# A change to a kernel

A Trainium2 kernel in raw Bass. Each change is traced through the code before it is run; then its result is given, and at the end why.

## The inputs

From the reference program:

~~~python
D_MODEL = 2048
BATCH = 1
SEQ = 256
DEPTH = 2
N_MIXERS = 4
HEAD_DIM = 128
N_HEADS = D_MODEL // HEAD_DIM
N_KV_HEADS = 4
GROUP = N_HEADS // N_KV_HEADS
INNER = N_HEADS * HEAD_DIM
KV_WIDTH = N_KV_HEADS * HEAD_DIM
IDX_HEADS = 16
IDX_DIM = 64
DSA_TOPK = 256
MOBA_BLOCK = 256
MOBA_TOPK = 3
RET_HEADS = 8
RET_QK_DIM = D_MODEL // RET_HEADS
RET_V_DIM = 2 * RET_QK_DIM
RET_INNER = RET_HEADS * RET_V_DIM
RET_CHUNK = 128
Q_BLOCK = 128
ROPE_THETA = 10000.0
EPS = 1e-6
NEG = -1e30
A_WIDTHS = (INNER, KV_WIDTH, KV_WIDTH, INNER, IDX_HEADS * IDX_DIM, IDX_DIM, IDX_HEADS)
B_WIDTHS = (INNER, KV_WIDTH, KV_WIDTH, INNER)
C_WIDTHS = (RET_HEADS * RET_QK_DIM, RET_HEADS * RET_QK_DIM, RET_INNER, RET_INNER)
D_WIDTHS = (INNER, INNER, INNER, INNER, N_HEADS)
DEPTH_2 = 1
NSA_HEADS = 8
NSA_KV_HEADS = 2
NSA_GROUP = NSA_HEADS // NSA_KV_HEADS
NSA_DIM = NSA_HEADS * HEAD_DIM
NSA_KV_DIM = NSA_KV_HEADS * HEAD_DIM
CMP_BLOCK = 32
CMP_STRIDE = 16
SEL_BLOCK = 64
SEL_TOPK = 16
def setup_inputs(seed=0):
    out = dict(first_inputs(seed))
    for name, value in second_inputs(seed + 1).items():
        if name != "x":
            out[name + "_2"] = value
    return out
def setup_inputs(seed=0):
    import zlib
    import numpy as np
    out = dict(_drawn_inputs(seed))
    spreads = {}
    factors = {'a_norm': 2.769,
     'a_q_norm': 8.0,
     'a_k_norm': 8.0,
     'b_norm': 8.0,
     'b_q_norm': 8.0,
     'b_k_norm': 8.0,
     'norm1_w_2': 17.15,
     'dn_norm_w_2': 60.224,
     'cmp_pe_k_2': 200.0,
     'cmp_pe_v_2': 200.0,
     'norm2_w_2': 31.648,
     'norm_f_w_2': 21.952,
     'cmp_w1_k_2': 14.158,
     'cmp_w2_k_2': 14.779,
     'cmp_w1_v_2': 4.279,
     'cmp_w2_v_2': 3.425}
    for name, (base, spread) in spreads.items():
        noise = np.random.default_rng([zlib.crc32(name.encode()), seed]).standard_normal(out[name].shape)
        drawn = base * np.exp(spread * noise) if base else spread * noise
        out[name] = __import__('jax').numpy.asarray(drawn.astype(out[name].dtype))
    for name, factor in factors.items():
        out[name] = (out[name] * factor).astype(out[name].dtype)
    return out
~~~

## The kernel

This version passes the check below. Parts that the changes do not touch are left out, as marked.

~~~python
# ... lines 1 to 5 stand in the diff
F32 = mybir.dt.float32
F32R = mybir.dt.float32r
ALU = mybir.AluOpType
ACT = mybir.ActivationFunctionType
AX = mybir.AxisListType
P = 128
T = 256
TB = T // P
D = 2048
CH = 512
QK = 4
HK = 2
NC_D = D // CH
# ... lines 19 to 21 left out
KEEP = min(256, T // 4)
EPS = 1e-6
NEG = -1e30
REMOVED = -3e38
N2 = 8
NC2 = (T - 32) // 16 + 1
DH = 8
# ... lines 29 to 34 stand in the diff
PADC = 32
INDEX_COL = 5120
Q_COL, KV_COL, GATE_COL = 0, N2 * HD, N2 * HD + 6 * 2 * HD
DN_COL = GATE_COL + 3 * N2
Z_COL = DN_COL + 3 * DH * HD
AB_COL = Z_COL + DH * HD
MERGE_COL = AB_COL + 2 * DH
# ... lines 42 to 87 left out
class Signals:
# ... lines 89 to 97 left out
    def did(self, name, *key, by=1):
        sem, line = self.sem(name), SEMAPHORE_OF.get(name, name)
        self.count[line] += by
        assert (name,) + key not in self.value, (name, key)
        self.value[(name,) + key] = self.count[line]
        return sem, by
    def at(self, name, *key):
        sem = self.sem(name)
        if self.told is None:
            return sem, 1
        return sem, self.told[(name,) + key]
Chunk = namedtuple("Chunk", "name first quads parts width row0 k0 xs fresh taker tiles")
def weight_plan():
    chunks, at = [], 0
    def add(name, parts, taker, quads=4, row0=0, k0=0, xs="X", fresh=None, tiles=QK):
        nonlocal at
        chunks.append(Chunk(name, at, quads, parts, sum(p[2] for p in parts), row0, k0, xs, fresh, taker, tiles))
# ... lines 115 to 158 left out
def side_plan(chunks):
    by = {c.name: c for c in chunks}
# ... lines 161 to 163 left out
    first = lambda n: 4 * by[n].first
    after = lambda n: 4 * (by[n].first + by[n].quads)
# ... lines 166 to 187 left out
    for before, l in (("a", "b"), ("b", "c"), ("c", "d")):
# ... lines 189 to 235 left out
def tiles_of(buffer, ch, half):
    mine = buffer[:, half * HK:(half + 1) * HK, :]
    if ch.tiles == QK:
        return mine[:, :, 0:ch.width]
    n = ch.tiles // 2
    return mine.rearrange("p k n -> p (k n)")[:, 0:n * ch.width].rearrange("p (k n) -> p k n", k=n)
def sides_of(tasks, starts, visit, live):
    for name, *args in starts.get(visit, ()):
        if name in tasks:
            live.append(tasks[name](*args))
    for g in list(live):
        if next(g, "over") == "over":
            live.remove(g)
def memory(nc, ctx):
    M = Names()
    sb = lambda name, shape, dt=F32: ctx.enter_context(nc.sbuf_tensor(name, shape, dt))[tuple(slice(0, n) for n in shape)]
    M.X = sb("X", [P, TB, D])
    XH, XL = sb("XH", [P, D // P, T], F32R), sb("XL", [P, D // P, T], F32R)
    M.W = [sb(f"W{i}", [P, QK, CH]) for i in range(4)]
    M.WH = [sb(f"WH{i}", [P, QK, CH], F32R) for i in range(2)]
    M.WL = [sb(f"WL{i}", [P, QK, CH], F32R) for i in range(2)]
    bank = lambda name: ctx.enter_context(nc.psum_tensor(name, [P, CH], F32))
    M.ACC = [bank(f"ACC{t}") for t in range(TB)]
    M.TP = [bank(f"TP{i}") for i in range(2)]
    M.banks = ctx.enter_context(nc.psum_tensor("SCPV", [P, 4, CH], F32))[:, :, :]
    M.SC, M.PV = [M.banks[:, i, :] for i in range(2)], [M.banks[:, 2 + i, :] for i in range(2)]
    M.consts = sb("consts", [P, CONST_COLS])
    c = lambda n: M.consts[:, CONST_AT[n][0]:CONST_AT[n][1]]
    by_block = lambda n: c(n).rearrange("p (t w) -> p t w", t=TB)
    M.ident, M.causal = c("identity"), c("causal")
    M.cos, M.sin, M.cos_i, M.sin_i = by_block("cos"), by_block("sin"), by_block("cos_index"), by_block("sin_index")
    M.gains = sb("gains", [P, 4, D // P])
    M.ss, M.rs = sb("sums_of_squares", [P, 5, NC_D, TB]), sb("reciprocal_roots", [P, 5, TB])
    M.sq8, M.NM, M.SUM = sb("head_squares", [P, 16]), sb("maxima", [P, GRP, TB]), sb("denominators", [P, GRP, TB])
    M.rq = [sb(f"query_roots{g}", [P, TB, GRP]) for g in range(2)]
    M.small = sb("small_tables", [P, 8, TB * DH])
    M.NAR = sb("narrow", [P, TB, NAR])
    M.dn_norms, roots = sb("delta_norms", [P, 2, 8]), sb("root_steps", [P, 116])
    M.root_of, M.root_room, n = {}, {}, 0
    for name, size in dict(norm=TB, keys=8, queries=8, dn0=8, dn1=8, dn_out=16).items():
        M.root_of[name], M.root_room[name], n = roots[:, n:n + size], roots[:, n + size:n + 2 * size], n + 2 * size
    early = ExitStack()
    A = early.enter_context(nc.sbuf_tensor("arena", [P, 22720], F32))
# ... lines 279 to 286 left out
    M.G = [cut(1024 * i, TB, CH) for i in range(2)]
    M.QI, M.QIT = cut(0, TB, IH * ID), cut(2048, IH // 2, T)
    M.K, M.KT, M.V, M.Q = cut(4096, TB, CH), cut(5120, NKV, T), cut(6144, TB, CH), cut(7168, TB, D)
    M.TM, M.SQ = cut(11264, 2 * CH), cut(12288, 2 * CH)
    own_att = lambda at: (cut(at, GRP, T), [cut(at + 1024 + 384 * i, 3 * P) for i in range(2)], [cut(at + 1792 + 384 * i, 3 * P) for i in range(2)],
                          [cut(at + 2560 + 384 * i, 3 * P) for i in range(2)])
    M.att = own_att(13312)
    M.REL, M.SCORE, M.MASK = [cut(16640 + 384 * i, 3 * P) for i in range(4)], cut(18176, 3 * P), cut(18560, 3 * P)
    M.NT = {"a.kw": cut(6144, T), "c.nar": cut(12288, T)}
    M.KW, M.KI, M.WI, M.KIT, M.TOP = cut(18944, TB, ID + IH), cut(21200, TB, 2, 2 * ID), cut(19360, TB, IH), cut(21712, 2, T), cut(19648, TB, 8)
    M.tables = cut(19664, 4, TB, HD)
    M.QKG = cut(20688, 2, 2, HD)
    M.YT = [cut(1024 * c, HQ, T) for c in range(3)]
    M.m4 = []
# ... lines 301 to 307 left out
        for n, at in dict(TB=room[11], PB=room[11] + 256, LB=room[16], MB=room[16] + 256, SB=room[10]).items():
            m[n] = cut(at, TB, HQ, BK)
        M.m4.append(m)
    M.dn_squares = cut(9216, TB, DH * HD)
    M.RAW = [cut(9216 + 1024 * c, TB, CH) for c in range(3)]
    M.KV = cut(12288, TB, 6 * 2 * HD)
    M.OD, M.ZG = cut(15360, TB, DH * HD), cut(17408, TB, DH * HD)
    dn = {}
    at = 19456
    for n, size in dict(ones=P, tri=P, lower=P, levels=2 * P, blocks=P, small=6 * BK, conv=24 * 4, dt=DH, alog=DH).items():
        dn[n], at = cut(at, size), at + size
    M.dn, M.dn_consts = dn, cut(19456, 6 * P + 6 * BK)
    M.TM3 = cut(20848, 1024)
    M.MG0, M.MG1 = cut(0, TB, D), cut(9216, TB, D)
    M.HT, M.quarters = [cut(i * HD, HD) for i in range(2)], cut(2 * HD, 2 * NC2)
    M.W1, M.BL = cut(4096, 32, HD), cut(8192, 32, PADC)
    M.att3 = own_att(4096)
    M.BD, M.CP, M.CPT = cut(7424, 2, HQ, HD), cut(8448, TB, P), cut(8704, TB, P)
    M.Q2, M.KC = cut(9216, TB, N2 * HD), cut(11264, 4, T)
    M.ON = cut(17408, TB, N2 * HD)
    M.KS, M.KCT, M.GV4 = cut(19456, 4, T), cut(20480, 2 * PADC), cut(20544, 2 * P)
    M.CW, M.MC, M.NG = cut(21872, 2, HD + 32), cut(22192, TB * HQ * PADC + HQ + TB), cut(22454, HD)
    M.H1, M.GB = [cut(22582 + 30 * j, 2 * NC2) for j in range(2)], cut(22642, 3, TB, N2)
    M.GBS, M.CS = cut(22690, TB, HQ), cut(22698, TB * HQ)
    early.close()
    SG, H = [sb(f"SG{i}", [P, TB, CH]) for i in range(2)], [sb(f"H{i}", [P, TB, CH]) for i in range(2)]
# ... lines 334 to 339 stand in the diff
    nc, M, a, at, did = K.nc, K.M, K.a, K.at, K.did
    sp = nc.sync
    for ch in K.chunks:
        for q in range(ch.quads):
            n = ch.first + q
            if n < NC_D:
                cs = slice(n * CH, (n + 1) * CH)
                sp.dma_start(M.X[:, :, cs], a["x"][0, :, cs].rearrange("(t p) d -> p t d", p=P)).then_inc(*did(f"x_landed{n}", by=16))
            if n >= 4:
                sp.wait_ge(*at("weights_rest", n - 4, 1))
            row = ch.row0 + q * QK * P
            place = 0
            for w, col, width in ch.parts:
                src = a[w][0][row:row + ch.tiles * P, col:col + width].rearrange("(k p) n -> p k n", p=P)
                if ch.tiles != QK:
                    for half in range(2):
                        ks = slice(half * ch.tiles // 2, (half + 1) * ch.tiles // 2)
# ... lines 357 to 369 stand in the diff
    TP, SC, PV, ident = M.TP, M.SC, M.PV, M.ident
    emptied = {}
    def wait_empty(bank):
        if bank in emptied:
            pe.wait_ge(*at(*emptied[bank]))
    def turn(key, c):
        src, ready = K.turned[key]
        if ready(c):
            pe.wait_ge(*at(*ready(c)))
        for j in range(2):
            wait_empty(f"TP{j}")
            for k in range(2):
                for t in range(TB):
                    col = (2 * j + k) * P
                    ins = TR(TP[j][:, (2 * k + t) * P:(2 * k + t + 1) * P], src(c)[:, t, col:col + P], ident)
# ... lines 385 to 387 left out
    def keys(l):
        for _ in range(8):
# ... lines 390 to 409 left out
    def heads_attended(l, g, QT, PT, kt, vt):
        for i in range(GRP + 2):
            if i < GRP:
                b = i % 2
                wait_empty(f"SC{b}")
                MM(SC[b][:, 0:P], QT[:, i, 0:P], kt(0, P), start=True, stop=True)
                MM(SC[b][:, P:3 * P], QT[:, i, P:T], kt(0, T), start=True, stop=True).then_inc(*did("scores_multiplied", l, g, i))
# ... lines 417 to 426 left out
            if i >= 2:
# ... lines 428 to 433 left out
                MM(PV[b][:, HD:2 * HD], PT[b][:, 2 * P:3 * P], vt(1), start=False, stop=True).then_inc(*did("outputs_multiplied", l, g, h))
# ... lines 435 to 439 left out
        return (M.att if l in "ab" else M.att3)[2]
# ... lines 441 to 448 left out
    def index():
# ... lines 450 to 468 left out
        for h in range(IH):
# ... lines 470 to 473 left out
            MM(banks[b][:, P:3 * P], M.QIT[:, h // 2, P:T], M.KIT[:, h % 2, :], start=True, stop=True).then_inc(*did("index_scored", h))
            emptied[name] = ("index_taken", h)
            yield
    def dn_gates():
        for _ in range(5):
# ... lines 479 to 483 left out
        MM(TP[0][:, TB * DH:2 * TB * DH], M.dn["ones"], G, start=True, stop=True).then_inc(*did("dn_summed"))
# ... lines 485 to 497 left out
    def dn_norms(i, s):
        sc, pv, ones = SC[s], PV[s], M.dn["ones"]
        for _ in range(3):
            yield
        wait_empty(f"SC{s}")
# ... lines 503 to 508 left out
        for _ in range(5):
# ... lines 510 to 512 left out
        MM(pv[:, :], ones, K.dn_sq(s, 1), start=True, stop=True).then_inc(*did("dn_norm_rows", i, s))
        emptied[f"PV{s}"] = ("dn_normed", i, s)
        yield
    def dn(i):
# ... lines 517 to 520 left out
        part = lambda n: slice(BK * n, BK * (n + 1))
# ... lines 522 to 656 left out
    def compress(j):
        for _ in range(4):
            yield
        wait_empty(f"SC{j}")
# ... lines 661 to 675 left out
        MM(TP[j][:, 0:2 * NC2], M.HT[j], M.quarters, start=True, stop=True).then_inc(*did("hidden_summed", j))
# ... lines 677 to 702 left out
    def nsa_attend(g):
# ... lines 704 to 710 left out
        for t in range(TB):
            for h in range(HQ):
                c = (t * HQ + h) * PADC
                ins = MM(SC[0][:, c:c + PADC], QT[:, h, t * P:(t + 1) * P], M.KCT[:, g * PADC:(g + 1) * PADC], start=True, stop=True)
        ins.then_inc(*did("compressed_scored", g))
        emptied["SC0"] = ("compressed_masked", g)
        for _ in range(6):
# ... lines 718 to 720 left out
        for t in range(TB):
            ins = TR(TP[0][:, t * P:(t + 1) * P], M.CP[:, t, :], ident)
# ... lines 723 to 727 left out
        for t in range(TB):
            wait_empty(f"PV{t}")
            MM(PV[t][:, :], M.CPT[:, t, :], M.BD[:, g, :, :].rearrange("p h d -> p (h d)"), start=True, stop=True).then_inc(*did("compressed_outputs", g, t))
            emptied[f"PV{t}"] = ("compressed_stored", g, t)
        yield
        for b in (1, 2):
            kind = (3, 5)[b - 1]
            yield from heads_attended("c", (g, b), QT, PT, lambda t0, n: M.KS[:, 2 * (b - 1) + g, t0:t0 + n],
                                      lambda t: M.KV[:, t, kind * 2 * HD + g * HD:kind * 2 * HD + (g + 1) * HD])
# ... lines 737 to 744 stand in the diff
        w = K.width_of[name]
        pe.wait_ge(*at("acc_taken_act", name, 0))
        wait_empty("TP0")
        for t in range(TB):
            ins = TR(TP[0][:, t * w:(t + 1) * w], M.NT[name][0:w, t * P:(t + 1) * P], ident[0:w, 0:w])
        ins.then_inc(*did("narrow_transposed", name))
        emptied["TP0"] = ("narrow_taken", name)
        yield
    tasks["narrow"], tasks["second_turn"] = narrow, second_turn
    live, visit, taken = [], 0, [None] * TB
    for ch in K.chunks:
        hi, lo = M.hi[ch.xs], M.lo[ch.xs]
        if ch.tiles != QK:
            n, out = ch.first, M.ACC[0][0:ch.width, 0:T]
            pe.wait_ge(*at(*taken[0], 0))
# ... lines 760 to 766 stand in the diff
                    MM(out, WH[:, j, :], lo[:, k, :], start=False, stop=False)
                    ins = MM(out, WL[:, j, :], hi[:, k, :], start=False, stop=k == ch.tiles - 1)
                ins.then_inc(*did("multiplied", n, part // 2, part % 2))
                sides_of(tasks, K.starts, visit, live)
# ... lines 771 to 779 stand in the diff
                    pe.wait_ge(*at("turned", ch.fresh, 2 * q + half))
                for t in range(TB):
                    if q == 0 and half == 0 and taken[t]:
                        pe.wait_ge(*at(*taken[t], t))
                    out = M.ACC[t][:, 0:ch.width]
                    for k in range(half * HK, (half + 1) * HK):
                        x = ch.k0 + q * QK + k
                        hx, lx = hi[:, x, t * P:(t + 1) * P], lo[:, x, t * P:(t + 1) * P]
                        MM(out, hx, WH[:, k, 0:ch.width], start=q == 0 and k == 0, stop=False)
                        MM(out, hx, WL[:, k, 0:ch.width], start=False, stop=False)
                        ins = MM(out, lx, WH[:, k, 0:ch.width], start=False, stop=last and k == QK - 1)
                    ins.then_inc(*did("multiplied", n, half, t))
                    sides_of(tasks, K.starts, visit, live)
                    visit += 1
        taken = [("acc_taken_" + ch.taker, ch.name)] * TB
    assert not live
def act_program(K):
    nc, M, a, at, did = K.nc, K.M, K.a, K.at, K.did
    act = nc.scalar
    held = [None]
    def A(out, in_, func, **how):
        if func in (ACT.Exp, ACT.Ln):
            if held[0] != "log_exp":
                act.preload_act_table_set("natural_log_exp_and_others")
            held[0] = "log_exp"
        elif func in (ACT.Silu, ACT.Sigmoid, ACT.Gelu_apprx_tanh):
            held[0] = func
        return nc.scalar.activation(out, in_, func, **how)
    TP, SC, PV = M.TP, M.SC, M.PV
    rsx = {"a": 0, "b": 1, "c": 2, "d": 3}
    scale_of = lambda l, t: M.rs[:, rsx[l], t:t + 1]
    def turn(key, c):
        gain, hi, k0 = K.gain_of(key), M.hi[K.xs_of(key)], K.k0_of(key)
        for j in range(2):
            k = k0 + 4 * c + 2 * j
            act.wait_ge(*at("transposed", key, 2 * c + j))
            if gain is None:
                A(hi[:, k:k + 2, :].rearrange("p k t -> p (k t)"), TP[j][:, :], ACT.Copy).then_inc(*did("turned_hi", key, 2 * c + j))
            else:
                A(hi[:, k, :], TP[j][:, 0:T], ACT.Copy, scale=gain[:, k:k + 1])
                A(hi[:, k + 1, :], TP[j][:, T:2 * T], ACT.Copy, scale=gain[:, k + 1:k + 2]).then_inc(*did("turned_hi", key, 2 * c + j))
            yield
    def squares(l, c):
        i = "abcdf".index(l)
        if l == "f" and c == 0:
            act.preload_act_table_set("natural_log_exp_and_others")
            held[0] = "log_exp"
        if c:
            act.wait_ge(*at("squares_summed", l, c - 1))
        for t in range(TB):
            if l == "a":
                act.wait_ge(*at(f"x_landed{c}"))
            else:
                act.wait_ge(*at("acc_taken_dve", {"b": "a.o", "c": "b.o", "d": "c.o", "f": "d.p2c"}[l] + str(c), t))
            ins = A(M.SQ[:, t * CH:(t + 1) * CH] if l in "abc" else K.square_room[:, t, :], M.X[:, t, c * CH:(c + 1) * CH], ACT.Square, accum_out=M.ss[:, i, c, t:t + 1])
        ins.then_inc(*did("squares_summed", l, c))
        yield
    def roots(l):
        i = "abcdf".index(l)
        act.wait_ge(*at("mean_squares", l))
        A(M.rs[:, i, :], M.root_of["norm"], ACT.Ln).then_inc(*did("log_mean_squares", l))
        act.wait_ge(*at("log_mean_squares", l))
        A(M.rs[:, i, :], M.rs[:, i, :], ACT.Exp, scale=-0.5).then_inc(*did("root_estimates", l))
        yield
    def keys(l):
        act.wait_ge(*at("acc_taken_act", l + ".k", 1))
        A(M.SQ, M.K.rearrange("p t w -> p (t w)"), ACT.Square).then_inc(*did("keys_squared", l))
# ... lines 847 to 849 left out
        A(M.sq8[:, 0:8], M.root_of["keys"], ACT.Ln).then_inc(*did("key_logs", l))
        act.wait_ge(*at("key_logs", l))
        A(M.sq8[:, 0:8], M.sq8[:, 0:8], ACT.Exp, scale=-0.5).then_inc(*did("key_root_estimates", l))
        for _ in range(7):
            yield
        for j in range(2):
            act.wait_ge(*at("keys_transposed", l, j))
            A(M.KT[:, 2 * j:2 * j + 2, :].rearrange("p h t -> p (h t)"), TP[j][:, :], ACT.Copy).then_inc(*did("keys_turned", l, j))
            yield
    def queries(l, g):
        act.wait_ge(*at("acc_taken_act", f"{l}.q{g}", 1))
        A(M.SQ.rearrange("p (t w) -> p t w", t=TB), M.Q[:, :, g * CH:(g + 1) * CH], ACT.Square).then_inc(*did("queries_squared", l, g))
# ... lines 862 to 865 left out
        A(rq, M.root_of["queries"], ACT.Ln).then_inc(*did("query_logs", l, g))
        act.wait_ge(*at("query_logs", l, g))
        A(rq, rq, ACT.Exp, scale=-0.5).then_inc(*did("query_root_estimates", l, g))
        yield
    def queries_turned(l, g, QT):
        yield
        for j in range(2):
            act.wait_ge(*at("queries_transposed", l, g, j))
            A(QT[:, 2 * j:2 * j + 2, :].rearrange("p h t -> p (h t)"), TP[j][:, :], ACT.Copy).then_inc(*did("queries_turned", l, g, j))
            yield
    def heads_attended(l, g, att, store=None):
        QT, LG, PR, PT = att
        for i in range(GRP + 2):
            yield
            if 1 <= i <= GRP:
                h = i - 1
                act.wait_ge(*at("probs_transposed", l, g, h))
                A(PT[h % 2], TP[h % 2][:, 0:3 * P], ACT.Copy).then_inc(*did("probs_turned", l, g, h))
# ... lines 884 to 886 left out
            if i < GRP:
# ... lines 888 to 890 left out
                A(PR[b][:, P:3 * P], LG[b][:, P:3 * P], ACT.Exp, bias=M.NM[:, i, 1:2], accum_out=M.SUM[:, i, 1:2]).then_inc(*did("probs_exponentiated", l, g, i))
            yield
    def attend(l, g):
        yield from queries_turned(l, g, M.att[0])
        def store(h):
# ... lines 896 to 899 left out
            A(M.Q[:, 1, c:c + HD], PV[h % 2][:, HD:2 * HD], ACT.Copy, scale=M.SUM[:, h, 1:2]).then_inc(*did("outputs_taken", l, g, h))
        yield from heads_attended(l, g, M.att, store)
    def index():
        for j in range(IH // 4):
            act.wait_ge(*at("index_transposed", j))
            A(M.QIT[:, 2 * j:2 * j + 2, :].rearrange("p j t -> p (j t)"), TP[j % 2][:, :], ACT.Copy).then_inc(*did("index_turned", j))
            yield
        act.wait_ge(*at("index_transposed", 4))
        A(M.KIT.rearrange("p n t -> p (n t)"), TP[0][:, :], ACT.Copy).then_inc(*did("index_turned", 4))
        yield
        banks = SC + PV
        for h in range(IH):
# ... lines 912 to 914 left out
            A(M.REL[h % 4], banks[h % 4][:, 0:3 * P], ACT.Relu, scale=ID ** -0.5).then_inc(*did("index_taken", h))
            yield
    def dn_gates():
# ... lines 918 to 924 left out
        A(E1, E1, ACT.Exp, scale=-1.0).then_inc(*did("dn_rates_exp"))
# ... lines 926 to 930 left out
        nc.scalar.activation(E1, E1, ACT.Ln, bias=1.0).then_inc(*did("dn_rates_log"))
# ... lines 932 to 950 left out
        for _ in range(3):
# ... lines 952 to 961 left out
        for _ in range(3):
# ... lines 963 to 967 left out
        A(norms, norms, ACT.Exp, scale=-0.5).then_inc(*did("dn_norm_estimates", i, s))
        yield
    def dn(i):
        m, banks = M.m4[i], M.banks
        part = lambda n: slice(BK * n, BK * (n + 1))
# ... lines 973 to 1035 left out
    def dn_out():
        for i in range(2):
            act.wait_ge(*at("dn_outputs_taken", i, 1))
        A(K.dn_out_room, M.OD, ACT.Square).then_inc(*did("dn_out_squared"))
# ... lines 1040 to 1043 left out
        A(M.sq8, M.root_of["dn_out"], ACT.Ln).then_inc(*did("dn_out_logs"))
        act.wait_ge(*at("dn_out_logs"))
        A(M.sq8, M.sq8, ACT.Exp, scale=-0.5).then_inc(*did("dn_out_roots"))
        yield
    def compress_turn():
        yield
        for n in range(2):
            act.wait_ge(*at("compress_transposed", n))
            A(M.KC[:, 2 * n:2 * n + 2, :].rearrange("p h t -> p (h t)"), TP[n][:, :], ACT.Copy).then_inc(*did("compress_turned", n))
            yield
    def compress(j):
        for _ in range(6):
            yield
        act.wait_ge(*at("hidden_multiplied", j))
        A(M.HT[j], SC[j][:, 0:HD], ACT.Copy).then_inc(*did("hidden_taken", j))
# ... lines 1059 to 1064 left out
    def nsa_keys():
        yield
        for j in range(2):
            act.wait_ge(*at("nsa_keys_transposed", j))
            A(M.KS[:, 2 * j:2 * j + 2, :].rearrange("p h t -> p (h t)"), TP[j][:, :], ACT.Copy).then_inc(*did("nsa_keys_turned", j))
            yield
    def nsa_attend(g):
# ... lines 1072 to 1075 left out
        A(M.CP, M.CP, ACT.Exp).then_inc(*did("compressed_exponentiated", g))
        for _ in range(5):
            yield
        act.wait_ge(*at("compressed_transposed", g))
        A(M.CPT.rearrange("p t n -> p (t n)"), TP[0][:, 0:T], ACT.Copy).then_inc(*did("compressed_turned", g))
        yield
        yield
        for t in range(TB):
            act.wait_ge(*at("compressed_outputs", g, t))
            A(M.ON[:, t, g * CH:(g + 1) * CH], PV[t][:, :], ACT.Copy).then_inc(*did("compressed_stored", g, t))
# ... lines 1086 to 1094 left out
    def narrow(name):
        w, to = K.width_of[name], {"a.kw": M.KW, "c.nar": M.NAR}[name]
        yield
        act.wait_ge(*at("reciprocal_roots", name[0]))
# ... lines 1099 to 1103 left out
    def take(ch, t):
        l, name = ch.name[0], ch.name[2:]
        if ch.tiles != QK:
            if t == 1:
                act.wait_ge(*at("multiplied", ch.first, 1, 1))
                A(M.NT[ch.name][0:ch.width, :], M.ACC[0][0:ch.width, 0:T], ACT.Copy).then_inc(*did("acc_taken_act", ch.name, 0))
# ... lines 1110 to 1120 left out
        elif name.startswith("mg"):
            i = int(name[2])
            out, f = (M.MG0, M.MG1)[i // 4][:, t, (i % 4) * CH:(i % 4 + 1) * CH], ACT.Copy
        elif l == "c" and name[0] in "qkv":
            out, f = M.RAW["qkv".index(name[0])][:, t, :], ACT.Copy
        elif name[0] == "z":
            i = int(name[1])
            out, f = M.ZG[:, t, i * CH:(i + 1) * CH], ACT.Silu
        elif l == "d":
            out, f = M.SG[int(name[1:]) % 2][:, t, :], ACT.Silu
        elif name == "k":
            out, f = M.K[:, t, :], ACT.Copy
        elif name == "v":
            out, f = M.V[:, t, :], ACT.Copy
        elif name[0] == "q":
            g = int(name[1])
            out, f = M.Q[:, t, g * CH:(g + 1) * CH], ACT.Copy
        else:
            out, f = M.G[int(name[1]) % 2][:, t, :], ACT.Silu
        if t == 0:
            act.wait_ge(*at("reciprocal_roots", l))
            if K.room_of(ch.name):
                act.wait_ge(*at(*K.room_of(ch.name)))
        act.wait_ge(*at("multiplied", ch.first + ch.quads - 1, 1, t))
# ... lines 1145 to 1155 stand in the diff
    act.dma_start(M.gains[:, :, :], a["norm_gains"]).then_inc(*did("gains_landed", by=16))
    act.preload_act_table_set("natural_log_exp_and_others")
    held[0] = "log_exp"
    act.wait_ge(*at("gains_landed"))
    for n in range(2):
        for half, _ in enumerate(turn("x.a", n)):
            round_up(n, half)
    act.dma_start(M.consts[:, P:], a["consts"][:, P:]).then_inc(*did("consts_landed", by=16))
    act.dma_start(M.QKG.rearrange("p l n w -> p (l n w)"), a["qk_gains"].partition_broadcast(P)).then_inc(*did("qk_gains_landed", by=16))
    live, visit = [], 0
    for ch in K.chunks:
        for q in range(ch.quads):
            n = ch.first + q
            for half in range(2):
                for t in range(TB):
                    if q == ch.quads - 1 and half == 1 and ch.taker == "act":
                        take(ch, t)
                    sides_of(tasks, K.starts, visit, live)
                    visit += 1
# ... lines 1175 to 1191 stand in the diff
    TP, SC, PV = M.TP, M.SC, M.PV
    heads = lambda ap: ap.rearrange("p t (h w) -> p t h w", w=HD)
    def turn(key, c):
        gain, hi, lo, k0 = K.gain_of(key), M.hi[K.xs_of(key)], M.lo[K.xs_of(key)], K.k0_of(key)
        for j in range(2):
            k = k0 + 4 * c + 2 * j
            dve.wait_ge(*at("turned_hi", key, 2 * c + j))
            if gain is None:
                two = lambda x: x[:, k:k + 2, :].rearrange("p k t -> p (k t)")
                TT(two(lo), TP[j][:, :], two(hi).bitcast(F32), ALU.subtract).then_inc(*did("turned", key, 2 * c + j))
            else:
                STT(lo[:, k, :], TP[j][:, 0:T], gain[:, k:k + 1], hi[:, k, :].bitcast(F32), ALU.mult, ALU.subtract)
                STT(lo[:, k + 1, :], TP[j][:, T:2 * T], gain[:, k + 1:k + 2], hi[:, k + 1, :].bitcast(F32), ALU.mult, ALU.subtract).then_inc(*did("turned", key, 2 * c + j))
            yield
    def roots(l):
        i = "abcdf".index(l)
        for c in range(NC_D):
            dve.wait_ge(*at("squares_summed", l, c))
        sums, room = M.root_of["norm"], M.root_room["norm"]
        V.tensor_reduce(sums, M.ss[:, i].rearrange("p c t -> p t c"), AX.X, ALU.add).then_inc(*did("square_totals", l))
        dve.wait_ge(*at("square_totals", l))
        TS(sums, sums, 1.0 / D, EPS, ALU.mult, ALU.add).then_inc(*did("mean_squares", l))
        dve.wait_ge(*at("root_estimates", l))
        refine(sums, M.rs[:, i, :], room, "norm", l).then_inc(*did("reciprocal_roots", l))
        yield
# ... lines 1217 to 1229 left out
    def refine(x, y, room, *key):
        TT(room, y, y, ALU.mult).then_inc(*did("refined", 0, *key))
        dve.wait_ge(*at("refined", 0, *key))
        STT(room, room, -0.5, x, ALU.mult, ALU.mult).then_inc(*did("refined", 1, *key))
        dve.wait_ge(*at("refined", 1, *key))
        return STT(y, room, 1.5, y, ALU.add, ALU.mult)
# ... lines 1236 to 1248 left out
    def keys(l):
        yield
        dve.wait_ge(*at("keys_squared", l))
        sums, room = M.root_of["keys"], M.root_room["keys"]
        V.tensor_reduce(sums, M.SQ.rearrange("p (n w) -> p n w", w=HD), AX.X, ALU.add).then_inc(*did("key_square_sums", l))
        dve.wait_ge(*at("key_square_sums", l))
        TS(sums, sums, 1.0 / HD, EPS, ALU.mult, ALU.add).then_inc(*did("key_squares", l))
# ... lines 1256 to 1258 left out
        refine(sums, M.sq8[:, 0:8], room, "keys", l).then_inc(*did("key_roots", l))
# ... lines 1260 to 1267 left out
    def queries(l, g):
# ... lines 1269 to 1271 left out
        sums, room = M.root_of["queries"], M.root_room["queries"]
        V.tensor_reduce(sums, M.SQ.rearrange("p (n w) -> p n w", w=HD), AX.X, ALU.add).then_inc(*did("query_square_sums", l, g))
        dve.wait_ge(*at("query_square_sums", l, g))
        TS(sums, sums, HD * EPS, None, ALU.add).then_inc(*did("query_squares", l, g))
# ... lines 1276 to 1278 left out
        refine(sums, rq, room, "queries", l, g).then_inc(*did("query_roots", l, g))
        yield from rotate(heads(M.Q[:, :, g * CH:(g + 1) * CH]), M.tables[:, 0], M.tables[:, 1], GRP, HD, M.TM, ("queries", l, g))
        yield
    def heads_attended(l, g, att, mask, root, store):
        QT, LG, PR, PT = att
        for i in range(GRP + 2):
            yield
            if i < GRP:
# ... lines 1287 to 1291 left out
                STT(LG[b][:, P:3 * P], SC[b][:, P:3 * P], root(1, i), mask[:, P:3 * P], ALU.mult, ALU.add).then_inc(*did("scores_masked", l, g, i))
                dve.wait_ge(*at("scores_masked", l, g, i))
                V.tensor_reduce(M.NM[:, i, 0:1], LG[b][:, 0:P], AX.X, ALU.max, negate=True)
                V.tensor_reduce(M.NM[:, i, 1:2], LG[b][:, P:3 * P], AX.X, ALU.max, negate=True).then_inc(*did("scores_topped", l, g, i))
# ... lines 1296 to 1299 left out
            if i < GRP:
                dve.wait_ge(*at("probs_exponentiated", l, g, i))
                V.reciprocal(M.SUM[:, i, :], M.SUM[:, i, :]).then_inc(*did("denominators_inverted", l, g, i))
# ... lines 1303 to 1320 left out
    def index():
        dve.wait_ge(*at("narrow_taken", "a.kw"))
        dve.wait_ge(*at("index_rotated", 1))
        for _ in rotate(by_head(M.KW[:, :, 0:ID], 1), M.cos_i, M.sin_i, 1, ID, M.TM, ("index", 2)):
# ... lines 1325 to 1329 left out
        TS(M.WI, M.KW[:, :, ID:ID + IH], IH ** -0.5, None, ALU.mult).then_inc(*did("index_keys_roped"))
        for _ in range(IH // 4 + 1):
# ... lines 1332 to 1365 left out
    def dn_gates():
        by = lambda ap: ap.rearrange("p (t h) -> p t h", t=TB)
# ... lines 1368 to 1372 left out
        for _ in range(3):
# ... lines 1374 to 1380 left out
        for _ in range(4):
# ... lines 1382 to 1415 left out
    def dn_norms(i, s):
        sc, pv, y = SC[s], PV[s], M.YT[1][:, s * PH:(s + 1) * PH, :].rearrange("p h w -> p (h w)")
        sums, norms = M.root_of[f"dn{s}"], M.dn_norms[:, s, :]
        n = PH * TB
        for _ in range(4):
# ... lines 1421 to 1431 left out
        for _ in range(3):
# ... lines 1433 to 1436 left out
    def dn(i):
# ... lines 1438 to 1533 left out
        V.tensor_copy(m["STATE"], heads(PV[0][:, :])).then_inc(*did("dn_state", i))
# ... lines 1535 to 1540 left out
    def dn_out():
# ... lines 1542 to 1545 left out
        sums, room = M.root_of["dn_out"], M.root_room["dn_out"]
        V.tensor_reduce(sums, K.dn_out_room.rearrange("p t (h w) -> p (t h) w", w=HD), AX.X, ALU.add).then_inc(*did("dn_out_sums"))
        dve.wait_ge(*at("dn_out_sums"))
        TS(sums, sums, 1.0 / HD, EPS, ALU.mult, ALU.add).then_inc(*did("dn_out_squares"))
# ... lines 1550 to 1553 left out
        refine(sums, M.sq8, room, "dn_out").then_inc(*did("dn_out_inverse"))
# ... lines 1555 to 1570 left out
    def compress(j):
        dve.wait_ge(*at("compress_turned", 1))
        dve.wait_ge(*at("compress_weights_landed"))
        if j == 0:
            V.memset(M.BL[:, :, 2 * NC2:PADC], 0.0)
            V.tensor_reduce(M.quarters, M.ident.rearrange("p (j c) -> p c j", j=4)[:, 0:2 * NC2, :], AX.X, ALU.add).then_inc(*did("quarters_stacked"))
# ... lines 1577 to 1586 left out
    def compressed():
        V.memset(M.KCT, 0.0)
        V.memset(M.GV4, 0.0).then_inc(*did("hidden_cleared"))
# ... lines 1590 to 1596 left out
        for _ in range(3):
# ... lines 1598 to 1611 left out
    def nsa_attend(g):
        for _ in range(4):
# ... lines 1614 to 1619 left out
        STT(M.CP, SC[0][:, 0:TB * HQ * PADC].rearrange("p (t n) -> p t n", t=TB), HD ** -0.5, cmp_mask, ALU.mult, ALU.add).then_inc(*did("compressed_masked", g))
        dve.wait_ge(*at("compressed_masked", g))
        V.tensor_reduce(M.CS, cp, AX.X, ALU.max).then_inc(*did("compressed_maxima", g))
        dve.wait_ge(*at("compressed_maxima", g))
        TT(cp, cp, wide, ALU.subtract).then_inc(*did("compressed_topped", g))
# ... lines 1625 to 1627 left out
        V.tensor_reduce(M.CS, cp, AX.X, ALU.add).then_inc(*did("compressed_sums", g))
        dve.wait_ge(*at("compressed_sums", g))
        V.reciprocal(M.CS, M.CS).then_inc(*did("compressed_inverse", g))
# ... lines 1631 to 1636 left out
        for _ in range(6):
            yield
        scale = K.constant_root
# ... lines 1640 to 1654 left out
    def mixed(c):
        cs = slice(c * CH, (c + 1) * CH)
        dve.wait_ge(*at("acc_taken_dve", f"c.ud{c}", 1))
        TT(M.MG0[:, :, cs], M.MG0[:, :, cs], M.MG1[:, :, cs], ALU.add).then_inc(*did("mixed", c))
        yield
    def gained(c):
        dve.wait_ge(*at("final_gain_landed"))
        dve.wait_ge(*at("squares_summed", "f", c))
        x = M.X[:, :, c * CH:(c + 1) * CH]
        TT(x, x, M.NF[:, c * CH:(c + 1) * CH].unsqueeze(1).to_broadcast([P, TB, CH]), ALU.mult).then_inc(*did("gained", c))
        yield
    def take(ch, t):
        l, name = ch.name[0], ch.name[2:]
        acc = M.ACC[t][:, 0:ch.width]
# ... lines 1669 to 1674 left out
        dve.wait_ge(*at("multiplied", ch.first + ch.quads - 1, 1, t))
        if name[0] == "u" and l == "d":
            j = int(name[1:]) % 2
            ins = STT(M.H[j][:, t, :], acc, M.rs[:, 3, t:t + 1], M.SG[j][:, t, :], ALU.mult, ALU.mult)
        elif name[0] == "u":
            g = (M.MG0 if name[1] == "n" else M.MG1)[:, t, int(name[2]) * CH:(int(name[2]) + 1) * CH]
            ins = TT(g, acc, g, ALU.mult)
        else:
            c = int(name[-1])
            x = M.X[:, t, c * CH:(c + 1) * CH]
            ins = TT(x, acc, x, ALU.add)
        ins.then_inc(*did("acc_taken_dve", ch.name, t))
# ... lines 1687 to 1693 stand in the diff
    dve.wait_ge(*at("gains_landed"))
    for n in range(2):
        for half, _ in enumerate(turn("x.a", n)):
            rest(n, half)
    live, visit, owed = [], 0, None
    for ch in K.chunks:
        for q in range(ch.quads):
            n = ch.first + q
            for half in range(2):
# ... lines 1703 to 1722 stand in the diff
    pool.wait_ge(*at("tables_made", "b"))
    pool.wait_ge(*at("queries_roped", "b", NKV - 1))
    n = 0
    pool.dma_start(M.dn_consts, a["dn_consts"]).then_inc(*did("dn_consts_landed", 0, by=16))
    pool.dma_start(M.dn["conv"], a["dn_conv"]).then_inc(*did("dn_consts_landed", 1, by=16))
    pool.dma_start(M.dn["dt"], a["dt_bias_2"][0].partition_broadcast(P)).then_inc(*did("dn_consts_landed", 2, by=16))
    pool.dma_start(M.dn["alog"], a["a_log_2"][0].partition_broadcast(P)).then_inc(*did("dn_consts_landed", by=16))
    for j, kind in enumerate("kv"):
        pool.dma_start(M.CW[:, j, 0:HD], a[f"cmp_w2_{kind}_2"][0]).then_inc(*did("compress_weights_landed", kind, 0, by=16))
        pool.dma_start(M.CW[:, j, HD:], a[f"cmp_pe_{kind}_2"]).then_inc(*did("compress_weights_landed", kind, 1, by=16))
    pool.dma_start(M.NG, a["dn_norm_w_2"][0].partition_broadcast(P)).then_inc(*did("compress_weights_landed", "n", by=16))
    pool.dma_start(M.MC, a["cmp_masks"]).then_inc(*did("compress_weights_landed", by=16))
    pool.wait_ge(*at("dn_outputs_taken", 1, 1))
    pool.dma_start(M.W1, a["cmp_w1_k_2"][0].rearrange("(i d) e -> d i e", d=HD)).then_inc(*did("hidden_weights_landed0", by=16))
    pool.wait_ge(*at("hidden_multiplied", 0))
    pool.dma_start(M.W1, a["cmp_w1_v_2"][0].rearrange("(i d) e -> d i e", d=HD)).then_inc(*did("hidden_weights_landed1", by=16))
    pool.wait_ge(*at("turned", "x.d", 7))
    pool.dma_start(M.NF, a["norm_f_w_2"].partition_broadcast(P)).then_inc(*did("final_gain_landed", by=16))
def program(nc, a, out, told):
    with ExitStack() as ctx:
        S = Signals(nc, ctx, told)
        M = memory(nc, ctx)
        K = Names()
        K.nc, K.M, K.a, K.out, K.at, K.did = nc, M, a, out, S.at, S.did
        K.chunks = weight_plan()
# ... lines 1748 to 1753 stand in the diff
        K.dn_sq = lambda s, c: M.TM3[:, s * CH:(s + 1) * CH] if c == 0 else (M.m4[0]["VB"][1], M.m4[0]["KD"])[s].rearrange("p h w -> p (h w)")
        wide = lambda x: lambda c: x[:, :, c * CH:(c + 1) * CH]
        K.turned = {"x.a": (wide(M.X), lambda c: (f"x_landed{c}",)),
                    "x.b": (wide(M.X), lambda c: ("acc_taken_dve", f"a.o{c}", 1)),
                    "x.c": (wide(M.X), lambda c: ("acc_taken_dve", f"b.o{c}", 1)),
                    "x.d": (wide(M.X), lambda c: ("acc_taken_dve", f"c.o{c}", 1)),
# ... lines 1760 to 1765 left out
        for p, n in enumerate(FF_PARTS):
            K.turned[f"h{p}.d"] = (lambda c, done=done: M.H[(done + c) % 2], lambda c, done=done: ("acc_taken_dve", f"d.u{done + c}", 1))
            done += n
        K.gain_of = lambda key: M.gains[:, "abcd".index(key[2]), :] if key[0] == "x" else None
        K.xs_of = lambda key: "H" if key[0] == "h" else "X"
        K.k0_of = lambda key: 8 if key == "od.c" else 0
        K.rotated = lambda key: {"keys": ("keys_roped",), "queries": ("queries_roped",), "index": ("index_rotated",), "nsa": ("nsa_roped",),
                                 "nsa_queries": ("nsa_queries_roped",)}[key[0]] + key[1:]
        K.constant_root = HD ** -0.5
        K.room_of = room_of
# ... lines 1776 to 1815 left out
    for _ in range(2):
# ... lines 1817 to 1822 left out
~~~

## The check

Each version is built for the chip and then run in the instruction-level simulator with its race detector on. The run must end, and the outputs must be finite and agree with the reference within bounds. A version can fail by a data race, a semaphore race, a deadlock, NaN or inf, wrong values, a read of memory that it has not written, or a refusal by the build. The simulator fills memory that was never written with NaN and refuses most reads of bytes that still belong to an earlier tile.

## Change 1, to the kernel above

~~~diff
--- before.py
+++ after.py
@@ -1,5 +1,6 @@
 from collections import namedtuple
 from contextlib import ExitStack
+import itertools
 import numpy as np
 import concourse.bass as bass
 from concourse import mybir
@@ -29,6 +30,7 @@
 PH = 2
 F_FF = 5632
 FF_PARTS = (4, 4, 3)
+WARM = (10, 22)
 HQ = 4
 LEVELS = 7
 BK, BLOCK_LEVELS = 32, 5
@@ -334,6 +336,8 @@
     M.SG, M.H = SG, H
     HH, HL = sb("HH", [P, D // P, T], F32R), sb("HL", [P, D // P, T], F32R)
     M.NF = sb("final_gain", [P, D])
+    M.WH.append(sb("WH2", [P, QK, CH], F32R))
+    M.WL.append(sb("WL2", [P, QK, CH], F32R))
     M.hi, M.lo = {"X": XH, "H": HH}, {"X": XL, "H": HL}
     return M
 def sp_program(K):
@@ -357,13 +361,19 @@
                         sp.dma_start(tiles_of(M.W[n % 4], ch, half)[:, :, place:place + width], src[:, ks, :]).then_inc(*did(f"weights_landed{n % 4}", n, place, half, by=16))
                     place += width
                     continue
+                if n == 0:
+                    for half in range(2):
+                        ks = slice(half * HK, (half + 1) * HK)
+                        sp.dma_start(M.W[0][:, ks, :], src[:, ks, :]).then_inc(*did(("first_weights_landed", "weights_landed0")[half], 0, 0, half, by=16))
+                    continue
                 sp.dma_start(M.W[n % 4][:, :, place:place + width], src).then_inc(*did(f"weights_landed{n % 4}", n, place, by=16))
                 place += width
     for t in range(TB):
-        sp.wait_ge(*at("normalised", t))
-        sp.dma_start(K.out[0, t * P:(t + 1) * P, 2 * CH:], M.X[:, t, 2 * CH:]).then_inc(*did("x_stored", t, by=16))
-    sp.wait_ge(*at("x_stored", TB - 1))
-    sp.wait_ge(*at("x_stored_left", TB - 1))
+        for by, c in (("normalised", 2), ("normalised_left", 0), ("normalised", 3), ("normalised_left", 1)):
+            sp.wait_ge(*at(by, t, c))
+            cs = slice(c * CH, (c + 1) * CH)
+            sp.dma_start(K.out[0, t * P:(t + 1) * P, cs], M.X[:, t, cs]).then_inc(*did("x_stored", t, c, by=16))
+    sp.wait_ge(*at("x_stored", TB - 1, 1))
 def pe_program(K):
     nc, M, at, did = K.nc, K.M, K.at, K.did
     pe, MM, TR = nc.tensor, nc.tensor.matmul, nc.tensor.transpose
@@ -737,8 +747,12 @@
     tasks = dict(turn=turn, keys=keys, attend=attend, index=index, dn_gates=dn_gates, dn_conv=dn_conv, dn_norms=dn_norms, dn=dn,
                  compress_turn=compress_turn, compress=compress, nsa_keys=nsa_keys, compressed=compressed, nsa_attend=nsa_attend)
     pe.wait_ge(*at("identity_landed"))
+    for n in range(WARM[0]):
+        TR(SC[n % 2][:, 0:P], ident, ident)
     for _ in turn("x.a", 0):
         pass
+    for n in range(WARM[1]):
+        TR(SC[n % 2][:, 0:P], ident, ident)
     def second_turn():
         yield from turn("x.a", 1)
     def narrow(name):
@@ -760,7 +774,7 @@
             for part in range(4):
                 if part % 2 == 0:
                     pe.wait_ge(*at("weights_rest", n, part // 2))
-                WH, WL = tiles_of(M.WH[n % 2], ch, part // 2), tiles_of(M.WL[n % 2], ch, part // 2)
+                WH, WL = tiles_of(M.WH[K.pair(n)], ch, part // 2), tiles_of(M.WL[K.pair(n)], ch, part // 2)
                 for k in range(part * ch.tiles // 4, (part + 1) * ch.tiles // 4):
                     j = k % (ch.tiles // 2)
                     MM(out, WH[:, j, :], hi[:, k, :], start=k == 0, stop=False)
@@ -771,9 +785,28 @@
                 visit += 1
             taken[0] = ("acc_taken_act", ch.name)
             continue
+        if ch is K.chunks[-1]:
+            for t in range(TB):
+                for q, half in itertools.product(range(ch.quads), range(QK // HK)):
+                    n = ch.first + q
+                    WH, WL = M.WH[K.pair(n)], M.WL[K.pair(n)]
+                    if t == 0:
+                        pe.wait_ge(*at("weights_rest", n, half))
+                    if q == 0 and half == 0:
+                        pe.wait_ge(*at(*taken[t], t))
+                    for k in range(half * HK, (half + 1) * HK):
+                        x = q * QK + k
+                        hx, lx, final = hi[:, x, t * P:(t + 1) * P], lo[:, x, t * P:(t + 1) * P], x == ch.quads * QK - 1
+                        MM(M.ACC[t][:, :], hx, WH[:, k, :], start=x == 0, stop=False)
+                        MM(M.ACC[t][:, :], hx, WL[:, k, :], start=False, stop=False)
+                        ins = MM(M.ACC[t][:, :], lx, WH[:, k, :], start=False, stop=final)
+                    ins.then_inc(*did("multiplied", n, half, t))
+                    sides_of(tasks, K.starts, visit, live)
+                    visit += 1
+            continue
         for q in range(ch.quads):
             n, last = ch.first + q, q == ch.quads - 1
-            WH, WL = M.WH[n % 2], M.WL[n % 2]
+            WH, WL = M.WH[K.pair(n)], M.WL[K.pair(n)]
             for half in range(QK // HK):
                 pe.wait_ge(*at("weights_rest", n, half))
                 if ch.fresh:
@@ -1145,11 +1178,13 @@
         A(out, acc, f, scale=s).then_inc(*did("acc_taken_act", ch.name, t))
     def round_up(n, half):
         ch = K.chunk_of[n]
-        if half == 0:
+        if n == 0:
+            act.wait_ge(*at(("first_weights_landed", "weights_landed0")[half], 0, 0, half))
+        elif half == 0:
             act.wait_ge(*at(f"weights_landed{n % 4}", n, ch.width - ch.parts[-1][2], *(() if ch.tiles == QK else (1,))))
-        if n >= 2:
+        if 2 <= n < K.n_quads - 1:
             act.wait_ge(*at("multiplied", n - 2, half, 1))
-        A(tiles_of(M.WH[n % 2], ch, half), tiles_of(M.W[n % 4], ch, half), ACT.Copy).then_inc(*did("weights_rounded", n, half))
+        A(tiles_of(M.WH[K.pair(n)], ch, half), tiles_of(M.W[n % 4], ch, half), ACT.Copy).then_inc(*did("weights_rounded", n, half))
     tasks = dict(turn=turn, merge_gates=merge_gates, narrow=narrow, squares=squares, roots=roots, keys=keys, queries=queries, attend=attend, index=index, dn_gates=dn_gates, dn_conv=dn_conv,
                  dn_norms=dn_norms, dn=dn, dn_out=dn_out, compress_turn=compress_turn, compress=compress, nsa_keys=nsa_keys, nsa_attend=nsa_attend)
     act.dma_start(M.ident, a["consts"][:, 0:P]).then_inc(*did("identity_landed", by=16))
@@ -1175,17 +1210,19 @@
                 if n + 2 < K.n_quads:
                     round_up(n + 2, half)
     assert not live
-    for _ in squares("f", NC_D - 1):
-        pass
-    for _ in roots("f"):
-        pass
-    act.wait_ge(*at("gained", 1))
-    act.wait_ge(*at("reciprocal_roots", "f"))
     for t in range(TB):
-        x = M.X[:, t, 0:2 * CH]
-        A(x, x, ACT.Copy, scale=M.rs[:, 4, t:t + 1]).then_inc(*did("normalised_left", t))
-        act.wait_ge(*at("normalised_left", t))
-        act.dma_start(K.out[0, t * P:(t + 1) * P, 0:2 * CH], x).then_inc(*did("x_stored_left", t, by=16))
+        act.wait_ge(*at("acc_taken_dve", f"d.p2c{NC_D - 1}", t))
+        A(K.square_room[:, t, :], M.X[:, t, (NC_D - 1) * CH:], ACT.Square, accum_out=M.ss[:, 4, NC_D - 1, t:t + 1]).then_inc(*did("last_squares", t))
+        root = M.rs[:, 4, t:t + 1]
+        act.wait_ge(*at("mean_squares", "f", t))
+        A(root, M.root_of["norm"][:, t:t + 1], ACT.Ln).then_inc(*did("log_mean_squares", "f", t))
+        act.wait_ge(*at("log_mean_squares", "f", t))
+        A(root, root, ACT.Exp, scale=-0.5).then_inc(*did("root_estimates", "f", t))
+        act.wait_ge(*at("gained", 1))
+        act.wait_ge(*at("reciprocal_roots", "f", t))
+        for c in range(2):
+            x = M.X[:, t, c * CH:(c + 1) * CH]
+            A(x, x, ACT.Copy, scale=root).then_inc(*did("normalised_left", t, c))
 def dve_program(K):
     nc, M, at, did = K.nc, K.M, K.at, K.did
     dve, V, TT, TS, STT = nc.vector, nc.vector, nc.vector.tensor_tensor, nc.vector.tensor_scalar, nc.vector.scalar_tensor_tensor
@@ -1687,7 +1724,22 @@
     def rest(n, half):
         ch = K.chunk_of[n]
         dve.wait_ge(*at("weights_rounded", n, half))
-        TT(tiles_of(M.WL[n % 2], ch, half), tiles_of(M.W[n % 4], ch, half), tiles_of(M.WH[n % 2], ch, half).bitcast(F32), ALU.subtract).then_inc(*did("weights_rest", n, half))
+        TT(tiles_of(M.WL[K.pair(n)], ch, half), tiles_of(M.W[n % 4], ch, half), tiles_of(M.WH[K.pair(n)], ch, half).bitcast(F32), ALU.subtract).then_inc(*did("weights_rest", n, half))
+    def final(t):
+        sums, root = M.root_of["norm"][:, t:t + 1], M.rs[:, 4, t:t + 1]
+        for c in range(NC_D - 1):
+            dve.wait_ge(*at("squares_summed", "f", c))
+        dve.wait_ge(*at("last_squares", t))
+        V.tensor_reduce(sums, M.ss[:, 4, :, t], AX.X, ALU.add).then_inc(*did("square_totals", "f", t))
+        dve.wait_ge(*at("square_totals", "f", t))
+        TS(sums, sums, 1.0 / D, EPS, ALU.mult, ALU.add).then_inc(*did("mean_squares", "f", t))
+        dve.wait_ge(*at("root_estimates", "f", t))
+        refine(sums, root, M.root_room["norm"][:, t:t + 1], "norm", "f", t).then_inc(*did("reciprocal_roots", "f", t))
+        dve.wait_ge(*at("gained", 2))
+        dve.wait_ge(*at("reciprocal_roots", "f", t))
+        x, y = (M.X[:, t, c * CH:(c + 1) * CH] for c in (2, 3))
+        TS(x, x, root, None, ALU.mult).then_inc(*did("normalised", t, 2))
+        STT(y, y, root, M.NF[:, 3 * CH:], ALU.mult, ALU.mult).then_inc(*did("normalised", t, 3))
     tasks = dict(turn=turn, roots=roots, tables=tables, keys=keys, queries=queries, attend=attend, gate=gate, index_rope=index_rope, index=index,
                  dn_gates=dn_gates, dn_conv=dn_conv, dn_norms=dn_norms, dn=dn, dn_out=dn_out, nsa_rope=nsa_rope, compress=compress, compressed=compressed,
                  nsa_queries=nsa_queries, nsa_attend=nsa_attend, mixed=mixed, gained=gained)
@@ -1703,20 +1755,14 @@
                 for t in range(TB):
                     if q == ch.quads - 1 and half == 1 and ch.taker == "dve":
                         take(ch, t)
+                        if ch is K.chunks[-1]:
+                            final(t)
                     sides_of(tasks, K.starts, visit, live)
                     visit += 1
                     if t == 0 and owed:
                         rest(*owed)
                 owed = (n + 2, half) if n + 2 < K.n_quads else None
     assert not live
-    for _ in roots("f"):
-        pass
-    dve.wait_ge(*at("gained", 2))
-    dve.wait_ge(*at("reciprocal_roots", "f"))
-    for t in range(TB):
-        x, y = (M.X[:, t, c * CH:(c + 1) * CH] for c in (2, 3))
-        STT(y, y, M.rs[:, 4, t:t + 1], M.NF[:, 3 * CH:], ALU.mult, ALU.mult)
-        TS(x, x, M.rs[:, 4, t:t + 1], None, ALU.mult).then_inc(*did("normalised", t))
 def pool_program(K):
     nc, M, a, at, did = K.nc, K.M, K.a, K.at, K.did
     pool = nc.gpsimd
@@ -1748,6 +1794,7 @@
         K.starts = side_plan(K.chunks)
         K.chunk_of = {c.first + q: c for c in K.chunks for q in range(c.quads)}
         K.n_quads = len(K.chunk_of)
+        K.pair = lambda n: 2 if n == K.n_quads - 1 else n % 2
         K.width_of = {c.name: c.width for c in K.chunks}
         K.square_room = M.SG[1]
         K.dn_out_room = M.dn_squares
~~~

### Trace

1. The hunks in order.
 - Import: `itertools` is added.
 - `WARM = (10, 22)`: counts of extra transposes.
 - `memory`: `WH2` and `WL2`, each [128, 4, 512] F32R, 8 KiB per partition, placed after `NF`.
 - SP: quad 0's weights arrive in two DMAs on `first_weights_landed` and `weights_landed0`; the output leaves in eight DMAs on `x_stored`.
 - PE: warm transposes into `SC0`/`SC1`; `K.pair(n)` replaces `n % 2`; the last chunk runs with `t` outermost.
 - ACT: `round_up` has new waits for n = 0 and drops one for the last quad; the tail is per `t`, with `last_squares`.
 - DVE: `rest` uses `K.pair`; `final(t)` runs inside the loop after `take`; the old tail is removed.
 - `program`: `K.pair` gives 2 for the last quad.

2. Space for `WH2`/`WL2`. They come after `early.close()`, so the arena's 22720 × 4 = 90880 bytes are free again. SG and H take 4 × 4096 = 16384, HH and HL 32768, NF 8192, the new pair 16384: total 73728 bytes, which fits. PSUM still has 2 + 2 + 4 = 8 banks.

3. What did those bytes hold? If storage is reused from the arena's start, `WH2` is columns 14336 to 16384 and `WL2` 16384 to 18432, over old `KV`, `OD`, `ZG` and `ON`, among others. ACT writes `WH2` in `round_up(N-1, half)`, with N the quad count, at the end of phase d. Earlier in its stream ACT waited `multiplied` of N-4, a PE increment after every phase-c PE read; the skill's TensorE page says matmuls complete in program order. For DVE's reads of `OD` and `ON`, ACT has waited `acc_taken_dve` of `c.o*` and `d.p2*`, later on DVE's in-order queue. The `pool` DMA into `NF` ends at column 14336. DVE writes `WL2` after `weights_rounded`, so it inherits ACT's ordering. No overlap remains.

4. Quad 0. Half 0 signals `first_weights_landed` to 16, half 1 `weights_landed0` to 16; `round_up(0, half)` waits keys (0, 0, half), exactly those recorded. If quad 0 were a narrow chunk, the `continue` above would skip the new lines. A narrow chunk runs `at(*taken[0], 0)`, and `taken` starts as `[None] * TB`, so the first chunk is not narrow. Shapes are [128, 2, 512] on both sides if it has one 512-wide part; the plan is left out. Quad 4 raises `weights_landed0` next, but SP first waits `weights_rest` of (0, 1), which follows ACT's wait for 16. The two DMAs never fill one another's count.

5. Warm transposes. `TR(SC[n % 2][:, 0:P], ident, ident)` follows `identity_landed`: F32 128×128, in SBUF, output in PSUM, as in `turn`. Ten alternate between the banks before the first turn, twenty-two after. Nobody reads `SC` then; the printed first writers of its score regions use `start=True` on the same in-order engine. They leave has_written bits set, which a `start=True` clears over its bank. No other engine has used `SC` yet, so no collision arises.

6. Last chunk on PE. `FF_PARTS[2]` is 3, so the quads are N-3, N-2, N-1. Their pairs are one parity, the other parity, and 2: three distinct buffers, all live through both passes. Could a rewrite hit one between t = 0 and t = 1? `round_up` for N-3 and N-2 precede the chunk's use of them, and N-1 writes pair 2 only. The dropped wait would have been `multiplied(N-3, half, 1)`, which is now produced in the second pass, after PE needs N-1. Removing it avoids a cycle, and pair 2 has no earlier matmul reader.

7. Indices and flags there. `x = q * QK + k` runs 0 to 11; `k0` is omitted. `K.k0_of` gives 0 for the `h` keys, so the turned tiles of part 2 are HH tiles 0 to 11. `start` at x = 0 and `stop` at 11 per bank. For t = 0 the trips are (N-3,0), (N-3,1), (N-2,0) … (N-1,1); for t = 1 the same, with 12 visits in all, as before. PE has no `squares` or `gained` task, so the inner order of visits cannot shift those. Chunk-c0 order is preserved, though the `fresh` marker of the last chunk is left out.

8. Does PE starve at t = 0, quad N-1? DVE runs `rest(N-1, 0)` at visit 2 of the chunk (N-3, half 1, t 0) and `rest(N-1, 1)` at visit 4; its `take` calls are at visits 10 and 11. ACT issues the round-ups after the N-3 halves. These need only landed weights, so PE gets both. `take(ch, 0)` then waits `multiplied(N-1, 1, 0)`, while PE goes on in bank `ACC1`; DVE reads `ACC0`. The banks differ.

9. `final(0)` stands before the rest of DVE's loop. It waits `gained` of 2, which DVE itself increments in a side task. If that task were started at visit 10 or later, DVE would wait for itself. The starts in `side_plan` are left out. `gained(2)` needs `squares_summed("f", 2)`, which needs the takes of `d.p2c2`, ready at the chunk's start; the old program already finished it inside the 12 visits (`assert not live`). Only a start in the last two would hang; no printed line shows that, and it remains a risk.

10. ACT's tail no longer waits `squares_summed("f", 2)` before writing `square_room[:, t, :]`, which `squares("f", 2)` also wrote. Is that write-after-write ordered? ACT waits `acc_taken_dve` of `d.p2c3`, t. If step 9 holds, `gained(2)` precedes `take(0)` on DVE, and `gained` waits `squares_summed("f", c)`. So the increment ACT sees is after the old squares completed. For t = 1, `final(0)` gives the same wait explicitly. It closes through DVE.

11. The root chain at t = 0. ACT writes `ss[:, 4, 3, 0]` and raises `last_squares`; DVE waits it and chunks 0 to 2, reduces four values, waits, scales, raises `mean_squares`; ACT takes Ln, waits, Exp; DVE refines with its two waits and raises `reciprocal_roots`. Every same-engine read of a fresh result has a semaphore, as the skill's VectorE page requires. t = 1 uses other columns of `sums`, `root` and the room. The keys ("f", t) are distinct from ("d",), so the `did` assertion holds. Neither side waits for the other's later step.

12. Normalising. ACT scales chunks 0 and 1 after `gained` of 1; DVE scales chunk 2 after `gained` of 2, and chunk 3 with `NF` after `last_squares`, so ACT's read of chunk 3 is finished. SP's order (2, 0, 3, 1) waits each matching signal before its DMA. `x_stored` reaches 8 × 16 = 128, and the last key is (1, 1), so the only wait requires all eight. The removed `x_stored_left` has no remaining waiter among the printed lines.

13. Semaphore number: two new names and one dropped, a net of one. The table that shares lines is left out, so the total cannot be formed.

14. Weighing. No printed line yields a certain fault. The riskiest new access is ACT's write of `square_room` without its old wait, closed by `dve.wait_ge(*at("squares_summed", "f", c))` in `gained` ahead of the last take. The residual risks are the unseen start of `gained(2)`, a hang if late, and the semaphore count. The forecast is a pass.

Verdict before the run: it passes the check (chance of passing: 86 in 100).

### Result

The version passed the check. It also gave the right result on a Trainium2 chip.

## Why change 1 passed

A near version failed with a semaphore race:

~~~text
SemaphoreRace: Activation (I-13242) waits for semaphore $101 weights_landed0 >= 16, which can be met by SP (I-50) (incremented it to 16) and also by SP (I-51) (incremented it to 32): on hardware the wait may pass after either.
~~~

From that version to this one:

~~~diff
--- before.py
+++ after.py
@@ -365,5 +365,5 @@
                     for half in range(2):
                         ks = slice(half * HK, (half + 1) * HK)
-                        sp.dma_start(M.W[0][:, ks, :], src[:, ks, :]).then_inc(*did("weights_landed0", 0, 0, half, by=16))
+                        sp.dma_start(M.W[0][:, ks, :], src[:, ks, :]).then_inc(*did(("first_weights_landed", "weights_landed0")[half], 0, 0, half, by=16))
                     continue
                 sp.dma_start(M.W[n % 4][:, :, place:place + width], src).then_inc(*did(f"weights_landed{n % 4}", n, place, by=16))
@@ -1180,5 +1180,5 @@
         ch = K.chunk_of[n]
         if n == 0:
-            act.wait_ge(*at("weights_landed0", 0, 0, half))
+            act.wait_ge(*at(("first_weights_landed", "weights_landed0")[half], 0, 0, half))
         elif half == 0:
             act.wait_ge(*at(f"weights_landed{n % 4}", n, ch.width - ch.parts[-1][2], *(() if ch.tiles == QK else (1,))))
~~~

The easiest place to break is the split first load. Quad 0 now arrives by two SP DMAs, one per half of `M.W[0]`, issued with no wait between them. ACT's `round_up(0, 0)` must know that the first half has landed.

The line `did(("first_weights_landed", "weights_landed0")[half], 0, 0, half, by=16)` gives each DMA its own semaphore, and `round_up` waits on the same pair of names. Each wait for 16 can then be met only by its own DMA. The next user of `weights_landed0`, quad 4, is held on SP by `at("weights_rest", n - 4, 1)`, which comes after ACT's second wait.

The near version put both DMAs on `weights_landed0`. Its message names SP I-50, to 16, and SP I-51, to 32, either of which can satisfy `>= 16`. By the differing lines these are likely the two halves, and I-13242 the wait of half 0.

The rule is in the message and in the Trainium skill's DMA page: two DMAs in flight sharing one semaphore can fill each other's count, so a wait for one of them alone needs a semaphore that the other does not raise.

The trace in hindsight. The forecast was right. Step 4 decided it: it matched both names and keys, found "The two DMAs never fill one another's count", and showed that quad 4 is held back. The near run confirms that this separation is needed.

Step 3 assumes where the freed storage is reused; steps 4, 7, 9 and 13 lean on left-out lines for the first chunk's parts, the last chunk's `fresh` marker, the start of `gained(2)`, and the semaphore total. The pass settles step 9's hang and step 13's count for the checked build; the chip run also gave the right result.

To carry over. When one DMA is split into two that are in flight together and a consumer waits for the first alone, check that each has its own semaphore, and that the next DMA on either semaphore is held until the earlier wait has passed or the increments which that wait counts have been made.
